# Transformer block: differential attention, pooling branch, top-4-of-32 expert MLP, final layer norm

A Trainium2 kernel in raw Bass, and a series of changes to it. Each change is traced through the code, then its result is given.

The kernel runs five engine programs that order themselves only through semaphores. The first part normalizes the tokens, builds adaptive scales, runs four attention heads and a pooling branch, and then routes each token to four of 32 experts. The expert part walks a table `gtab` of up to 42 groups of at most 384 slots: sync streams weights into six `ring` slots, gpsimd gathers token rows into `xg` and scatter-adds results into `acc_dram`, tensor does the transposes and matmuls in PSUM, and scalar and vector evacuate them. Semaphores such as `x_here`, `xt_psum`, `xt_ready` and `y_ready` rise by a fixed amount per group, some from a seeded start, so each wait names a group and a step. A last loop normalizes `acc_dram` and stores the output.

## The inputs

The reference program's inputs, by name, type and shape:

~~~text
x: float32 [1, 1024, 1024]
c: float32 [1, 1024]
w_ada: float32 [1, 1024, 6144]
b_ada: float32 [1, 6144]
w_in: float32 [1, 1024, 2048]
lambda_q1: float32 [1, 64]
lambda_k1: float32 [1, 64]
lambda_q2: float32 [1, 64]
lambda_k2: float32 [1, 64]
subln_g: float32 [1, 128]
rel_bias: float32 [32, 4]
w_pool: float32 [1, 4, 128, 128]
b_pool: float32 [1, 4, 128]
pool_scale: float32 [1, 512]
w_out: float32 [1, 1024, 1024]
ln1_g: float32 [1, 1024]
ln1_b: float32 [1, 1024]
w_router: float32 [1, 1024, 32]
b_router: float32 [1, 32]
w_gate_up: float32 [1, 32, 1024, 2048]
b_gate_up: float32 [1, 32, 2048]
w_down: float32 [1, 32, 1024, 1024]
b_down: float32 [1, 32, 1024]
ln2_g: float32 [1, 1024]
ln2_b: float32 [1, 1024]
~~~

## The kernel

This version passes the check below. Parts that the changes do not touch are left out, as marked.

~~~python
from contextlib import ExitStack
import concourse.bass as bass
from concourse import mybir
ALU = mybir.AluOpType
ACT = mybir.ActivationFunctionType
F32 = mybir.dt.float32
BF16 = mybir.dt.bfloat16
I32 = mybir.dt.int32
U32 = mybir.dt.uint32
AX = mybir.AxisListType.X
P = 128
D = 1024
S = 1024
KT = D // P
TT = S // P
HEADS = 4
HD = 64
WINDOWS = (2, 4, 8, 16)
PAD = max(WINDOWS)
E = 32
TOPK = 4
SLOTS = 1024
GROUP = 384
WIDTHS = tuple(range(P, GROUP + 1, 32))
MAX_GROUPS = 42
X_PER_BANK = {1: 4, 2: 2, 3: 1}
STEPS_HEAD = 56
GT = 48
CHUNK = 8 * 512
ALPHA = 2.0 ** 0.25
EPS = 1e-5
LIMIT = 7.0
SIG = 1.702
LAM_INIT = 0.2
MASKED = -1.0e30
NEAR = 2 * P
REL = 3 * P
def build(nc, x, cols_in, rows_in, lnrows, rel_bias, bucket_hot, w_ada, w_head, w_u, w_pool,
          w_out, w_router, w_gu, w_dn, b_moe, out):
    bias_dram = nc.dram_tensor("bias_dram", [HEADS, REL], F32, kind="Internal").ap()
    h2_dram = nc.dram_tensor("h2_dram", [2 * S, D], F32, kind="Internal").ap()
    acc_dram = nc.dram_tensor("acc_dram", [2 * S, D], F32, kind="Internal").ap()
    slot_dram = nc.dram_tensor("slot_dram", [E * SLOTS + P, 2], I32, kind="Internal").ap()
    with ExitStack() as ctx:
        def sb(name, shape, dt=F32):
            return ctx.enter_context(nc.sbuf_tensor(name, shape, dt))
        def sem(name):
            return ctx.enter_context(nc.semaphore(name))
# ... lines 49 to 64 left out
        lamv = sb("lamv", [P, 2, HD])
        iog = sb("iog", [1, GT])
        mod = sb("mod", [P, 24])
        st = sb("st", [P, 4, 6])
        mv = sb("mv", [P, 2])
        ln = sb("ln", [P, 4])
        lam = sb("lam", [P, 6])
        sm = sb("sm", [P, 2, 4])
        ss = sb("ss", [P, 3, TT * HEADS])
        cnt16 = sb("cnt16", [P, 2, PAD])
        top = sb("top", [P, TT, 8])
        topi = sb("topi", [P, TT, 8], U32)
        topf = sb("topf", [P, TT, TOPK])
# ... lines 78 to 81 left out
        dest = sb("dest", [P, TT * TOPK])
        desti = sb("desti", [P, TT * TOPK], I32)
        entry = sb("entry", [P, TT, TOPK, 2], I32)
        tokid = sb("tokid", [P, TT], I32)
        gtab = sb("gtab", [1, 7 * GT], I32)
        code_in = sb("code_in", [P, 3, 2], I32)
        code_mid = sb("code_mid", [P, 3, 2], I32)
        code_out = sb("code_out", [P, 3, 2], I32)
        bex = sb("bex", [P, 24])
        bdg = sb("bdg", [P, 8])
        ps = ctx.enter_context(nc.psum_tensor("ps", [P, 8, 512], F32))
        def bank(b, n=1):
            return ps[:, b:b + n, :].rearrange("p b n -> p (b n)")
        X = xarea[:].rearrange("p (t d) -> p t d", t=TT)
# ... lines 96 to 129 left out
        eu = et[:, 2:4, :]
        es = ubuf[:].rearrange("p i n -> p (i n)")[:, 0:4 * GROUP].rearrange("p (i n) -> p i n", i=4)
        esig = es[:, 0:2, :]
        eprod = es[:, 2:4, :]
        wslot = [ring[:, i, :].rearrange("p (k n) -> p k n", k=KT) for i in range(6)]
        zeros = xarea[:, 6 * D:8 * D]
        cols_loaded = sem("cols_loaded")
        small_loaded = sem("small_loaded")
        x_loaded = [sem(f"x_loaded{i}") for i in range(2)]
        ada_loaded = [sem(f"ada_loaded{i}") for i in range(4)]
        wu_loaded = sem("wu_loaded")
        head_loaded = sem("head_loaded")
        wout_loaded = sem("wout_loaded")
# ... lines 143 to 231 left out
        gathered = sem("gathered")
        scattered = sem("scattered")
        x_here = sem("x_here")
        y_added = sem("y_added")
        pool_waited = sem("pool_waited")
        experts_done = sem("experts_done")
        sp_waited = sem("sp_waited")
        pe_left = sem("pe_left")
        acc_loaded = [sem(f"acc_loaded{i}") for i in range(2)]
        fn_ready = sem("fn_ready")
        fg_ready = sem("fg_ready")
        out_ready = sem("out_ready")
        out_stored = [sem(f"out_stored{i}") for i in range(2)]
        block = ctx.enter_context(nc.Block())
        @block.sync
        def _(sp):
            sp.dma_start(cols[:], cols_in).then_inc(cols_loaded, 16)
            for hf in range(2):
                sp.dma_start(X[:, 4 * hf:4 * hf + 4, :],
                             x[hf * 512:hf * 512 + 512, :].rearrange("(t p) d -> p t d", p=P)).then_inc(x_loaded[hf], 16)
            for i in range(4):
                sp.dma_start(ring[:, i, :], w_ada[i]).then_inc(ada_loaded[i], 16)
            sp.dma_start(relb[:], rel_bias).then_inc(small_loaded, 16)
            sp.dma_start(hot, bucket_hot).then_inc(small_loaded, 16)
# ... lines 256 to 260 left out
            sp.wait_ge(ada_psum, 1)
            sp.dma_start(ring[:, 0, :], w_u).then_inc(wu_loaded, 16)
            sp.wait_ge(ada_psum, 2)
            sp.dma_start(ring[:, 1, 0:KT * 384], w_head[0]).then_inc(head_loaded, 16)
            sp.wait_ge(brow_stored, 16)
            band = bass.AP(bias_dram.tensor, 0, [[1, P], [REL, HEADS], [1, NEAR]])
            sp.dma_start(nearup.rearrange("p (h n) -> p h n", h=HEADS), band).then_inc(near_loaded, 16)
            with sp.Fori(1, HEADS) as h:
                sp.wait_ge(qkv_psum, 3 * h)
                sp.dma_start(ring[:, 1, 0:KT * 384],
                             w_head[bass.ds(h, 1)].rearrange("a p n -> (a p) n")).then_inc(head_loaded, 16)
            sp.wait_ge(u_psum, 4)
            sp.dma_start(ring[:, 0, :], w_out[0]).then_inc(wout_loaded, 16)
            sp.wait_ge(qkv_psum, 3 * HEADS)
            sp.dma_start(ring[:, 1, :], w_out[1]).then_inc(wout_loaded, 16)
            sp.wait_ge(on_ready, 1)
            for i in range(2):
                sp.dma_start(ring[:, 2 + i % 2, :], w_ada[4 + i]).then_inc(ada_loaded[2 + i % 2], 16)
            sp.wait_ge(oT_psum, TT)
            sp.dma_start(rows[:], lnrows[0:5].partition_broadcast(P)).then_inc(rows_loaded, 16)
            for i in range(2, 8):
                sp.wait_ge(row_psum, i - 1)
                sp.dma_start(ring[:, 2 + i % 2, :], w_ada[4 + i]).then_inc(ada_loaded[2 + i % 2], 16)
            sp.wait_ge(zero_ready, 1)
            sp.dma_start(slot_dram[0:E * SLOTS, :].rearrange("(p a) c -> p (a c)", p=P), slotpat[:, 0:512]).then_inc(slots_cleared, 16)
            for t in range(TT):
                sp.wait_ge(ax_ready, t + 1)
                sp.dma_start(acc_dram[t * P:(t + 1) * P, :], ax).then_inc(ax_stored, 16)
                sp.wait_ge(h2_ready, t + 1)
                sp.dma_start(h2_dram[t * P:(t + 1) * P, :], h2).then_inc(h2_stored, 16)
# ... lines 291 to 295 left out
            sp.wait_ge(groups_ready, 1)
            with sp.Fori(0, MAX_GROUPS) as g:
                w = sp.value_load(gtab[0:1, bass.ds(g, 1)], min_val=0, max_val=GROUP)
                e = sp.value_load(gtab[0:1, bass.ds(g + 3 * GT, 1)], min_val=0, max_val=E - 1)
                with sp.If(w > 0):
                    for c in range(6):
                        if c == 1:
                            sp.wait_ge(x_here, g + 1)
                            sp.sem_inc(sp_waited, 1)
                        if c < 4:
                            sp.wait_ge(gu_psum, 8 * g + 2 * c + 2)
                        else:
                            sp.wait_ge(dn_psum, 8 * g + 4 * (c - 4) + 4)
                        sp.dma_start(ring[:, c, :],
                                     (w_gu[bass.ds(e, 1), c] if c < 4 else w_dn[bass.ds(e, 1), c - 4])
                                     .rearrange("a p n -> (a p) n")).then_inc(w_loaded[c], 16)
            sp.dma_start(rows[:, 3:5, :], lnrows[5:7].partition_broadcast(P)).then_inc(rows_loaded, 16)
            sp.wait_ge(experts_done, 1)
            def load_acc(t):
                sp.dma_start(tmp[:, t % 2, :], acc_dram[t * P:(t + 1) * P, :]).then_inc(acc_loaded[t % 2], 16)
            load_acc(0)
            load_acc(1)
            for t in range(TT):
                if t + 2 < TT:
                    sp.wait_ge(fn_ready, t + 1)
                    load_acc(t + 2)
                sp.wait_ge(out_ready, t + 1)
                sp.dma_start(out[0, t * P:(t + 1) * P, :], tmp[:, 6 + t % 2, :]).then_inc(out_stored[t % 2], 16)
            for i in range(2):
                sp.wait_ge(out_stored[i], 16 * TT // 2)
        @block.gpsimd
        def _(pool):
            step = [0]
            def link(ins):
                step[0] += 1
                ins.then_inc(pool_step, 1)
                pool.wait_ge(pool_step, step[0])
            link(pool.memset(ident[:], 0.0))
            pool.affine_select(out=ident[:], in_=ident[:], compare_op=ALU.not_equal, fill=1.0, base=0,
# ... lines 335 to 341 left out
            pool.affine_select(out=tri[:], in_=tri[:], compare_op=ALU.is_gt, fill=0.0, base=0,
                               pattern=[[1, P]], channel_multiplier=-1).then_inc(consts, 1)
            pool.iota(iote[:, 0, :], [[1, E]], base=0, channel_multiplier=0, allow_small_or_imprecise_dtypes=True).then_inc(consts, 1)
            pool.iota(iote[:, 1, :], [[SLOTS, E]], base=0, channel_multiplier=0, allow_small_or_imprecise_dtypes=True).then_inc(consts, 1)
            pool.iota(cnt16[:, 0, :], [[1, PAD]], base=1, channel_multiplier=0, allow_small_or_imprecise_dtypes=True).then_inc(consts, 1)
            pool.iota(tokid[:], [[P, TT]], base=0, channel_multiplier=1).then_inc(consts, 1)
            pool.iota(iog[:], [[1, GT]], base=0, channel_multiplier=0, allow_small_or_imprecise_dtypes=True).then_inc(consts, 1)
            pool.wait_ge(on_ready, 1)
            pool.iota(slotpat[:, 512:768], [[1, 256]], base=0, channel_multiplier=256).then_inc(pat_step, 1)
# ... lines 351 to 361 left out
            for j in range(TT * TOPK):
                pool.indirect_dma_start(out=slot_dram, out_offset=bass.IndirectOffsetOnAxis(ap=desti[:, j:j + 1], axis=0),
                                        in_=entry[:, j // TOPK, j % TOPK, :], in_offset=None,
                                        bounds_check=E * SLOTS - 1, oob_is_err=True).then_inc(slots_written, 16)
            pool.wait_ge(slots_written, 16 * TT * TOPK)
            pool.wait_ge(pads_stored, 16 * 8)
            pool.wait_ge(ax_stored, 16 * TT)
            pool.wait_ge(h2_stored, 16 * TT)
            pool.wait_ge(groups_ready, 1)
            def absorb():
                pool.sem_inc(pool_waited, 1)
            def gather(n, blocks, row, total):
                pool.dma_start(code_in[:, 0:blocks, :],
                               slot_dram[bass.ds(row, blocks * P), :].rearrange("(b p) c -> p b c", p=P)).then_inc(codes_loaded, 16)
                pool.wait_ge(codes_loaded, 16 * n + 16)
                pool.wait_ge(xt_psum, 8 * n + 8)
                absorb()
                for b in range(blocks):
                    pool.indirect_dma_start(out=xg[:, b, :], out_offset=None, in_=h2_dram,
                                            in_offset=bass.IndirectOffsetOnAxis(ap=code_in[:, b, 0:1], axis=0),
                                            bounds_check=2 * S - 1, oob_is_err=True).then_inc(gathered, 16)
                pool.wait_ge(gathered, 16 * total)
                pool.sem_inc(x_here, 1)
            pool.sem_inc(xt_psum, 8)
            pool.sem_inc(y_added, 1)
            for n in range(2):
                nb = pool.value_load(gtab[0:1, 5 * GT + n:5 * GT + n + 1], min_val=0, max_val=3)
                total = pool.value_load(gtab[0:1, 6 * GT + n:6 * GT + n + 1], min_val=1, max_val=3 * MAX_GROUPS)
                row = pool.value_load(gtab[0:1, 4 * GT + n:4 * GT + n + 1], min_val=0, max_val=E * SLOTS - 2 * P)
                if n:
                    link(pool.tensor_copy(code_mid[:], code_in[:]))
                for blocks in (1, 2, 3):
                    with pool.If(nb == blocks):
                        gather(n, blocks, row, total)
            with pool.Fori(0, MAX_GROUPS) as g:
                w = pool.value_load(gtab[0:1, bass.ds(g, 1)], min_val=0, max_val=GROUP)
                with pool.If(w > 0):
                    nx = pool.value_load(gtab[0:1, bass.ds(g + 2 * GT, 1)], min_val=0, max_val=4)
                    nb = pool.value_load(gtab[0:1, bass.ds(g + 5 * GT, 1)], min_val=0, max_val=3)
                    total = pool.value_load(gtab[0:1, bass.ds(g + 6 * GT, 1)], min_val=1, max_val=3 * MAX_GROUPS)
                    total_next = pool.value_load(gtab[0:1, bass.ds(g + 2 + 6 * GT, 1)], min_val=1, max_val=3 * MAX_GROUPS)
                    row = pool.value_load(gtab[0:1, bass.ds(g + 2 + 4 * GT, 1)], min_val=0, max_val=E * SLOTS - 2 * P)
                    pool.tensor_copy(code_out[:], code_mid[:]).then_inc(codes_held, 1)
                    pool.wait_ge(codes_held, g + 1)
                    absorb()
                    pool.tensor_copy(code_mid[:], code_in[:]).then_inc(codes_moved, 1)
                    pool.wait_ge(codes_moved, g + 1)
                    absorb()
                    with pool.If(nx == 1):
                        pool.sem_inc(x_here, 1)
                    for blocks in (1, 2, 3):
                        with pool.If(nx == blocks + 1):
                            gather(g + 2, blocks, row, total_next)
                    for blocks in (1, 2, 3):
                        with pool.If(nb == blocks):
                            pool.wait_ge(y_ready, 8 * g + 24)
                            absorb()
                            for b in range(blocks):
                                pool.indirect_dma_start(out=acc_dram, out_offset=bass.IndirectOffsetOnAxis(ap=code_out[:, b, 0:1], axis=0),
                                                        in_=ysb[:, b, :], in_offset=None, bounds_check=2 * S - 1,
                                                        oob_is_err=True, compute_op=ALU.add).then_inc(scattered, 16)
                            pool.wait_ge(scattered, 16 * total)
                            pool.sem_inc(y_added, 1)
                    pool.sem_inc(pool_waited, 1)
            pool.sem_inc(experts_done, 1)
            pool.wait_ge(rows_loaded, 32)
            for t in range(TT):
                pool.wait_ge(fn_ready, t + 1)
                if t >= 2:
                    pool.wait_ge(out_ready, t - 1)
                pool.tensor_tensor(tmp[:, 4 + t % 2, :], tmp[:, 2 + t % 2, :], rows[:, 3, :], ALU.mult).then_inc(fg_ready, 1)
        @block.tensor
        def _(pe):
            mm = nc.tensor.matmul
            tr = nc.tensor.transpose
            pe.wait_ge(small_loaded, 80)
            mm(ps[0:HEADS, 7, 0:REL], relb[:], hot, start=True, stop=True).then_inc(brow_psum, 1)
            pe.wait_ge(silu_ready, 1)
            def ada_cols(c, w, col):
                for ct in range(4):
                    for k in range(KT):
                        last = mm(ps[:, 6, col + ct:col + ct + 1], w[:, k, ct * P:(ct + 1) * P], silu[:, 0, k:k + 1],
                                  start=(k == 0), stop=(k == KT - 1))
                return last
# ... lines 446 to 453 left out
            for hf in range(2):
                pe.wait_ge(xh_ready, 4 * hf + 4)
                for k in range(KT):
                    n = 8 * hf + k
# ... lines 458 to 465 left out
            def pool_map(g):
                pe.wait_ge(pooled_ready, g + 1)
                if g:
                    pe.wait_ge(pool_out, g)
                for hf in range(2):
                    last = mm(ps[:, 4 + hf, :], wpool[:, g, :], ubuf[:, 2, PAD + hf * 512:PAD + hf * 512 + 512], start=True, stop=True)
                last.then_inc(pool_psum, 1)
# ... lines 473 to 502 left out
                def scores(q):
                    kend = (q + 1) * P
                    for m in range(2):
                        if q:
                            pe.wait_ge(p_ready, 16 * h + 16 + 2 * (q - 1) + m + 1)
                        for c in range(0, kend, 512):
                            n = min(512, kend - c)
                            last = mm(ps[:, 2 * m + c // 512, 0:n], qT[m * HD:(m + 1) * HD, q * P:(q + 1) * P],
                                      kT[m * HD:(m + 1) * HD, c:c + n], start=True, stop=True)
                        last.then_inc(s_psum, 1)
                def values(q):
                    pe.wait_ge(a_ready, TT * h + q + 1)
                    for c in range(q + 1):
                        last = tr(ps[:, 4 + c // 4, (c % 4) * P:(c % 4 + 1) * P], pr[:, q % 2, 0, c * P:(c + 1) * P], ident[:])
                    last.then_inc(at_psum, 1)
                    pe.wait_ge(at_ready, TT * h + TT + q + 1)
                    pe.wait_ge(o_ready, TT * h + q + 1)
                    for c in range(q + 1):
                        last = mm(ps[:, 6, 0:P], aT[:, c * P:(c + 1) * P], vv[:, c * P:(c + 1) * P], start=(c == 0), stop=(c == q))
                    last.then_inc(o_psum, 1)
# ... lines 523 to 548 left out
            def router(t):
                pe.wait_ge(h2_ready, t + 1)
                if t:
                    pe.wait_ge(h2T_ready, 2 * t)
                for k in range(KT):
                    last = tr(ps[:, 4 + k // 4, (k % 4) * P:(k % 4 + 1) * P], h2[:, k * P:(k + 1) * P], ident[:])
                    if k % 4 == 3:
                        last.then_inc(h2T_psum, 1)
                pe.wait_ge(h2T_ready, 2 * t + 2)
                for k in range(KT):
                    last = mm(ps[:, 6, t * E:(t + 1) * E], h2T[:, k, :], wrout[:, k, :], start=(k == 0), stop=(k == KT - 1))
                last.then_inc(log_psum, 1)
# ... lines 561 to 577 left out
                    mm(ps[:, 7, t * E:(t + 1) * E], tri[:] if u == t else ones[:], maskb[:, u, :], start=(u == 0), stop=(u == t))
            for u in range(TT):
                last = mm(ps[:, 7, TT * E:TT * E + E], ones[:], maskb[:, u, :], start=(u == 0), stop=(u == TT - 1))
            last.then_inc(rank_psum, 1)
            def turn_x(n, blocks):
                pe.wait_ge(x_here, n + 1)
                per = X_PER_BANK[blocks]
                for r in range(KT // per):
                    if r < 2:
                        pe.wait_ge(y_ready, 8 * n + 7 + r)
                    else:
                        pe.wait_ge(xt_ready, 8 * n + (r - 1) * per)
                    for i in range(per):
                        for b in range(blocks):
                            o = (i * blocks + b) * P
                            last = tr(ps[:, 6 + r % 2, o:o + P], xg[:, b, (r * per + i) * P:(r * per + i + 1) * P], ident[:])
                    last.then_inc(xt_psum, per)
            def gate_up(g, w):
                pe.wait_ge(xt_ready, 8 * g + 8)
                for j in range(KT):
                    c, o = j // 2, (j % 2) * P
                    if j % 2 == 0:
                        pe.wait_ge(w_loaded[c], 16 * g + 16)
                    pe.wait_ge(gu_read, 8 * g + j + 1)
                    for half, b in ((0, 0), (256, 1)):
                        for k in range(KT):
                            last = mm(ps[:, 2 * (j % 2) + b, 0:w], wslot[c][:, k, half + o:half + o + P], xT[:, k, 0:w],
                                      start=(k == 0), stop=(k == KT - 1))
                    last.then_inc(gu_psum, 1)
            def down(g, w):
                blocks = (w + P - 1) // P
                def turn_y(d):
                    pe.wait_ge(yT_ready, 8 * g + 8 + d + 1)
                    if d < 2:
                        pe.wait_ge(xt_ready, 8 * g + 16)
                    else:
                        pe.wait_ge(y_ready, 8 * g + 16 + d - 1)
                    for b in range(blocks):
                        last = tr(ps[:, 6 + d % 2, b * P:(b + 1) * P], yT[:, d % 2, b * P:(b + 1) * P], ident[:])
                    last.then_inc(yt_psum, 1)
                pe.wait_ge(act_ready, 8 * g + 16)
# ... lines 619 to 640 left out
                def widths(ws):
                    for w in ws:
                        with pe.If(wg == w):
                            gate_up(g, w)
                            for blocks in (1, 2, 3):
                                with pe.If(nx == blocks):
                                    turn_x(g + 1, blocks)
                            down(g, w)
                    pe.sem_inc(pe_left, 1)
# ... lines 650 to 658 left out
        def _(act):
            A = nc.scalar.activation
# ... lines 661 to 663 left out
            A(lam[:, 2:4], lam[:, 0:2], ACT.Exp).then_inc(lam_ready, 1)
            def root(n):
                act.wait_ge(var_ready, n + 1)
                A(ln[:, 1:2], ln[:, 0:1], ACT.Sqrt).then_inc(root_ready, 1)
            for t in range(TT):
                root(t)
                act.wait_ge(norm_ready, t + 1)
                A(xh[:, t, :], X[:, t, :], ACT.Identity, bias=ln[:, 3:4], scale=ln[:, 2:3]).then_inc(xh_ready, 1)
            act.wait_ge(mod_ready, 1)
            for n in range(16):
                act.wait_ge(h_psum, n + 1)
                A(hT[:, n % 8, (n // 8) * 512:(n // 8) * 512 + 512], ps[:, 4 + n % 2, :], ACT.Identity,
                  bias=mod[:, n % 8:n % 8 + 1], scale=mod[:, 8 + n % 8:9 + n % 8]).then_inc(h_ready, 1)
            act.sem_inc(p_ready, 16)
            act.sem_inc(at_ready, TT)
            with act.Fori(0, HEADS) as h:
                for j in range(2):
                    act.wait_ge(qkv_psum, 3 * h + j + 1)
                    A((qT, kT)[j], bank(2 * j, 2), ACT.Copy, scale=(HD ** -0.5, 1.0)[j]).then_inc(qk_ready, 1)
                act.wait_ge(qkv_psum, 3 * h + 3)
                A(vv, bank(4, 2), ACT.Copy).then_inc(v_ready, 1)
                def probs(q):
                    kend = (q + 1) * P
                    for m in range(2):
                        act.wait_ge(max_ready, 2 * (TT * h + q) + m + 1)
                        if m == 0:
                            act.wait_ge(at_psum, TT * h + q + 1)
                        A(pr[:, q % 2, m, 0:kend], bank(2 * m, 2)[:, 0:kend], ACT.Exp, bias=sm[:, m, 1:2],
                          accum_out=sm[:, m, 2:3]).then_inc(p_ready, 1)
                def evac(q):
                    act.wait_ge(at_psum, TT * h + q + 1 + 2)
                    A(aT[:, 0:(q + 1) * P], bank(4, 2)[:, 0:(q + 1) * P], ACT.Copy).then_inc(at_ready, 1)
# ... lines 696 to 700 left out
            act.wait_ge(ss_ready, 1)
            A(ss[:, 1, :], ss[:, 0, :], ACT.Sqrt).then_inc(root_ready, 1)
            for t in range(TT):
                root(TT + 2 * t)
                act.wait_ge(norm_ready, TT + 2 * t + 1)
                if t:
                    act.wait_ge(h2_ready, t)
                A(xn, r1, ACT.Identity, bias=ln[:, 3:4], scale=ln[:, 2:3]).then_inc(xn_ready, 1)
                act.wait_ge(x1_ready, t + 1)
                if t:
                    act.wait_ge(ax_stored, 16 * t)
                A(ax, x1, ACT.Copy, scale=ALPHA).then_inc(ax_ready, 1)
                root(TT + 2 * t + 1)
                act.wait_ge(norm_ready, TT + 2 * t + 2)
                A(xn, x1, ACT.Identity, bias=ln[:, 3:4], scale=ln[:, 2:3]).then_inc(xn_ready, 1)
                for b in range(2):
                    act.wait_ge(h2T_psum, 2 * t + b + 1)
# ... lines 718 to 722 left out
            def sigmoids(g, w):
                for j in range(KT):
                    act.wait_ge(g_ready, 8 * g + j + 1)
                    act.wait_ge(act_ready, 8 * g + 8 + j - 1)
                    A(esig[:, j % 2, 0:w], eg[:, j % 2, 0:w], ACT.Sigmoid, scale=SIG).then_inc(esig_ready, 1)
            def move_down(g, w):
                act.wait_ge(bdg_ready, g + 1)
                for d in range(KT):
                    act.wait_ge(dn_psum, 8 * g + 8 + d + 1)
                    act.wait_ge(yt_psum, 8 * g + 8 + d - 1)
                    A(yT[:, d % 2, 0:w], ps[:, 4 + d % 2, 0:w], ACT.Identity, bias=bdg[:, d:d + 1],
                      scale=mod[:, 16 + d:17 + d]).then_inc(yT_ready, 1)
            def load_biases(e):
                act.dma_start(bex[:], b_moe[bass.ds(e, 1)].rearrange("a p n -> (a p) n")).then_inc(bex_loaded, 16)
            act.wait_ge(groups_ready, 1)
            act.wait_ge(yT_cleared, 1)
            load_biases(act.value_load(gtab[0:1, 3 * GT:3 * GT + 1], min_val=0, max_val=E - 1))
            act.sem_inc(act_ready, 8)
            act.sem_inc(yT_ready, 8)
            act.sem_inc(yt_psum, 8)
            with act.Fori(0, MAX_GROUPS) as g:
                nb = act.value_load(gtab[0:1, bass.ds(g + 5 * GT, 1)], min_val=0, max_val=3)
                for blocks in (1, 2, 3):
                    with act.If(nb == blocks):
                        sigmoids(g, blocks * P)
                        act.wait_ge(act_ready, 8 * g + 16)
                        en = act.value_load(gtab[0:1, bass.ds(g + 1 + 3 * GT, 1)], min_val=0, max_val=E - 1)
                        load_biases(en)
                        move_down(g, blocks * P)
                        act.wait_ge(bex_loaded, 16 * g + 32)
                        act.sem_inc(act_step, 1)
            for t in range(TT):
                root(3 * TT + t)
                act.wait_ge(norm_ready, 3 * TT + t + 1)
                if t >= 2:
                    act.wait_ge(fg_ready, t - 1)
                A(tmp[:, 2 + t % 2, :], tmp[:, t % 2, :], ACT.Identity, bias=ln[:, 3:4], scale=ln[:, 2:3]).then_inc(fn_ready, 1)
        @block.vector
        def _(dve):
            V = nc.vector
            step = [0]
            def link(ins):
                step[0] += 1
                ins.then_inc(dve_step, 1)
                dve.wait_ge(dve_step, step[0])
            roots = [0]
            def stats(src, n, first_free=None):
                for i in range(2):
                    ins = V.bn_stats(st[:, i, :], src[:, i * 512:(i + 1) * 512])
                    if i:
                        link(ins)
                    else:
                        ins.then_inc(dve_step, 1)
                        step[0] += 1
                link(V.bn_aggr(mv[:], st[:, 0:2, :].rearrange("p a b -> p (a b)")))
                if first_free:
                    dve.wait_ge(*first_free)
                V.tensor_scalar(ln[:, 0:1], mv[:, 1:2], EPS, None, ALU.add).then_inc(var_ready, 1)
                dve.wait_ge(root_ready, roots[0] + 1)
                roots[0] += 1
                link(V.reciprocal(ln[:, 2:3], ln[:, 1:2]))
                V.scalar_tensor_tensor(out=ln[:, 3:4], in0=mv[:, 0:1], scalar=-1.0, in1=ln[:, 2:3],
                                       op0=ALU.mult, op1=ALU.mult).then_inc(norm_ready, 1)
                dve.wait_ge(norm_ready, n + 1)
            dve.wait_ge(sig_ready, 1)
            V.tensor_tensor(silu[:, 0, :], silu[:, 1, :], cols[:, 0:KT], ALU.mult).then_inc(silu_ready, 1)
# ... lines 789 to 793 left out
            link(V.tensor_copy(brow, ps[0:HEADS, 7, 0:REL]))
            V.tensor_scalar(brow, brow, brow[:, 0:1], None, ALU.subtract).then_inc(brow_ready, 1)
            dve.wait_ge(lam_ready, 1)
            link(V.tensor_tensor(lam[:, 4:5], lam[:, 3:4], lam[:, 2:3], ALU.subtract))
# ... lines 798 to 803 left out
            link(V.tensor_tensor(mod[:, 0:16], ps[:, 6, 0:16], cols[:, 8:24], ALU.add))
            V.tensor_scalar(mod[:, 8:16], mod[:, 8:16], 1.0, None, ALU.add).then_inc(mod_ready, 1)
            dve.wait_ge(flip_psum, 1)
            V.tensor_copy(near[:].rearrange("p h n -> p (h n)"), bank(0, 2)).then_inc(near_ready, 1)
# ... lines 808 to 812 left out
            for g, w in enumerate(WINDOWS):
                dve.wait_ge(u_psum, g + 1)
                ins = V.tensor_copy(ubuf[:, 0, PAD:], bank(2 * (g % 2), 2))
                ins.then_inc(u_ready, 1)
                dve.wait_ge(u_ready, g + 1)
                if g:
# ... lines 819 to 836 left out
            with dve.Fori(0, HEADS) as h:
                inner = [0]
                def hlink(ins):
                    inner[0] += 1
                    ins.then_inc(dve_step, 1)
                    dve.wait_ge(dve_step, loop_base + inner[0] + STEPS_HEAD * h)
                def softmax_max(q):
                    kend = (q + 1) * P
                    nk = min(NEAR, kend)
                    for m in range(2):
                        dve.wait_ge(s_psum, 2 * (TT * h + q) + m + 1)
                        s = bank(2 * m, 2)
                        hlink(V.tensor_tensor(s[:, kend - nk:kend], s[:, kend - nk:kend],
                                              near[:, bass.ds(h, 1), NEAR - nk:].rearrange("p a n -> p (a n)"), ALU.add))
                        hlink(V.tensor_reduce(sm[:, m, 0:1], s[:, 0:kend], AX, ALU.max))
                        V.tensor_scalar(sm[:, m, 1:2], sm[:, m, 0:1], -1.0, None, ALU.mult).then_inc(max_ready, 1)
                def combine(q):
                    kend = (q + 1) * P
                    dve.wait_ge(p_ready, 16 * h + 16 + 2 * q + 2)
                    hlink(V.reciprocal(sm[:, :, 3:4], sm[:, :, 2:3]))
                    hlink(V.tensor_scalar(sm[:, 1, 3:4], sm[:, 1, 3:4], lam[:, 5:6], None, ALU.mult))
                    hlink(V.tensor_scalar(pr[:, q % 2, 0, 0:kend], pr[:, q % 2, 0, 0:kend], sm[:, 0, 3:4], None, ALU.mult))
                    V.scalar_tensor_tensor(out=pr[:, q % 2, 0, 0:kend], in0=pr[:, q % 2, 1, 0:kend], scalar=sm[:, 1, 3:4],
                                           in1=pr[:, q % 2, 0, 0:kend], op0=ALU.mult, op1=ALU.add).then_inc(a_ready, 1)
                def keep(q):
                    dve.wait_ge(o_psum, TT * h + q + 1)
                    V.tensor_scalar(oall[:, q, bass.ds(h, 1), :].rearrange("p a e -> p (a e)"), ps[:, 6, 0:P], 1.0, None,
                                    ALU.mult).then_inc(o_ready, 1)
# ... lines 865 to 899 left out
            for t in range(TT):
                dve.wait_ge(mix_psum, t + 1)
                V.tensor_tensor(r1, bank(2 * (t % 2), 2), rows[:, 0, :], ALU.mult).then_inc(mix_read, 1)
                dve.wait_ge(mix_read, t + 1)
                link(V.scalar_tensor_tensor(out=r1, in0=X[:, t, :], scalar=ALPHA, in1=r1, op0=ALU.mult, op1=ALU.add))
                stats(r1, TT + 2 * t, (xn_ready, 2 * t) if t else None)
                dve.wait_ge(xg_ready, 2 * t + 1)
                V.tensor_tensor(x1, xn, rows[:, 4, :], ALU.add).then_inc(x1_ready, 1)
                dve.wait_ge(x1_ready, t + 1)
                stats(x1, TT + 2 * t + 1, (xn_ready, 2 * t + 1))
                dve.wait_ge(xg_ready, 2 * t + 2)
                if t:
                    dve.wait_ge(h2T_psum, 2 * t)
                    dve.wait_ge(h2_stored, 16 * t)
                V.tensor_tensor(h2, xn, rows[:, 1, :], ALU.add).then_inc(h2_ready, 1)
            V.memset(zeros, 0.0).then_inc(zero_ready, 1)
            dve.wait_ge(log_psum, TT)
# ... lines 917 to 954 left out
            def over_g(v):
                return v.unsqueeze(1).to_broadcast([1, GT, E])
            def over_e(v):
                return v.unsqueeze(2).to_broadcast([1, GT, E])
# ... lines 959 to 974 left out
            gtabf = rows[0:1, 1, 0:7 * GT]
            tab = gtabf.rearrange("p (i g) -> p i g", g=GT)
            link(V.memset(gtabf, 0.0))
            link(V.tensor_copy(tab[:, 0, :], wd))
            link(V.scalar_tensor_tensor(out=tab[:, 1, 0:GT - 1], in0=nb[:, 1:GT], scalar=1.0, in1=act_on[:, 0:GT - 1],
                                        op0=ALU.max, op1=ALU.mult))
            link(V.scalar_tensor_tensor(out=tab[:, 2, 0:GT - 2], in0=nb[:, 2:GT], scalar=1.0, in1=act_on[:, 0:GT - 2],
                                        op0=ALU.add, op1=ALU.mult))
            link(V.tensor_scalar(tab[:, 3, :], eg_, float(E - 1), None, ALU.min))
            link(V.tensor_scalar(r, r, float(GROUP), None, ALU.mult))
            link(V.scalar_tensor_tensor(out=r, in0=tab[:, 3, :], scalar=float(SLOTS), in1=r, op0=ALU.mult, op1=ALU.add))
            link(V.tensor_scalar(tab[:, 4, :], r, float(E * SLOTS - 2 * P), None, ALU.min))
            link(V.tensor_copy(tab[:, 5, :], nb))
            link(V.memset(act_on, 1.0))
            link(V.tensor_tensor_scan(tab[:, 6, :], act_on, nb, 0.0, ALU.mult, ALU.add))
            V.tensor_copy(gtab[:], gtabf).then_inc(groups_ready, 1)
            dve.wait_ge(groups_ready, 1)
            def activate(g, w):
# ... lines 993 to 995 left out
                def finish(j):
                    dve.wait_ge(esig_ready, 8 * g + j + 1)
                    V.tensor_tensor(actT[:, j, 0:w], eprod[:, j % 2, 0:w], esig[:, j % 2, 0:w], ALU.mult).then_inc(act_ready, 1)
# ... lines 999 to 1010 left out
                    dve.wait_ge(eu_step, 8 * g + j + 1)
                    V.tensor_tensor(eprod[:, j % 2, 0:w], eg[:, j % 2, 0:w], eu[:, j % 2, 0:w], ALU.mult).then_inc(prod_step, 1)
                    dve.wait_ge(prod_step, 8 * g + j + 1)
                finish(KT - 1)
            def move_x(n, blocks):
                dve.wait_ge(gu_psum, 8 * n + 8)
                per = X_PER_BANK[blocks]
                for r in range(KT // per):
                    dve.wait_ge(xt_psum, 8 * n + 8 + (r + 1) * per)
                    V.tensor_copy(xT[:, r * per:(r + 1) * per, 0:blocks * P],
                                  ps[:, 6 + r % 2, 0:per * blocks * P].rearrange("p (i n) -> p i n", i=per)).then_inc(xt_ready, per)
            def results(g, blocks):
                dve.wait_ge(codes_held, g + 1)
                dve.wait_ge(y_added, g + 1)
                for d in range(KT):
                    dve.wait_ge(yt_psum, 8 * g + 8 + d + 1)
                    V.tensor_tensor(ysb[:, 0:blocks, d * P:(d + 1) * P],
                                    ps[:, 6 + d % 2, 0:blocks * P].rearrange("p (b n) -> p b n", n=P),
                                    code_out[:, 0:blocks, 1:2].bitcast(F32).to_broadcast([P, blocks, P]), ALU.mult).then_inc(y_ready, 1)
            dve.sem_inc(gu_read, 2)
            dve.sem_inc(y_ready, 16)
# ... lines 1032 to 1042 left out
                    with dve.If(nx == blocks):
                        move_x(g + 1, blocks)
                for blocks in (1, 2, 3):
                    with dve.If(nb == blocks):
                        results(g, blocks)
            dve.wait_ge(rows_loaded, 32)
            for t in range(TT):
                dve.wait_ge(acc_loaded[t % 2], 16 * (t // 2 + 1))
                stats(tmp[:, t % 2, :], 3 * TT + t, (fn_ready, t) if t else None)
                dve.wait_ge(fg_ready, t + 1)
                if t >= 2:
                    dve.wait_ge(out_stored[t % 2], 16 * (t // 2))
                V.tensor_tensor(tmp[:, 6 + t % 2, :], tmp[:, 4 + t % 2, :], rows[:, 4, :], ALU.add).then_inc(out_ready, 1)
def buckets():
    import math
    import numpy as np
    rel = np.arange(REL) - (NEAR - 1)
    n = np.abs(rel)
    large = 8 + (np.log(np.maximum(n, 1).astype(np.float32) / np.float32(8)) / np.float32(math.log(16.0))
                 * np.float32(8)).astype(np.int32)
    bucket = (rel > 0) * 16 + np.where(n < 8, n, np.minimum(large, 15))
    hot = np.zeros((32, REL), np.float32)
    hot[bucket, np.arange(REL)] = 1.0
    return hot
def kernel(**inputs):
# ... lines 1068 to 1071 left out
    def columns(v):
        return v.reshape(-1, P).T
    def tiles(w, n):
        k, m = w.shape
        return w.reshape(k // P, P, m // n, n).transpose(2, 1, 0, 3).reshape(m // n, P, k // P * n)
# ... lines 1077 to 1103 left out
    args = [nc.dram_tensor(k, v.shape, mybir.dt.from_np(v.dtype), kind="ExternalInput").ap() for k, v in arrays.items()]
    out = nc.dram_tensor("out_0_dram", (1, S, D), F32, kind="ExternalOutput").ap()
# ... lines 1106 to 1109 left out
~~~

## The check

Each version is built for the chip and then run in the instruction-level simulator with its race detector on. The run must end, and the outputs must be finite and agree with the reference within bounds. A version can fail by a data race (a PSUM bank conflict among them), a semaphore race, a deadlock, NaN or inf, wrong values, a read of memory that it has not written, or a refusal by the build. The simulator fills memory that was never written with NaN and refuses most reads of bytes that still belong to an earlier tile.

## Change 1, to the kernel above

~~~diff
--- before.py
+++ after.py
@@ -29,6 +29,7 @@
 CHUNK = 8 * 512
 ALPHA = 2.0 ** 0.25
 EPS = 1e-5
+FIN_POOL = (1, 3, 5, 7)
 LIMIT = 7.0
 SIG = 1.702
 LAM_INIT = 0.2
@@ -68,6 +69,9 @@
         st = sb("st", [P, 4, 6])
         mv = sb("mv", [P, 2])
         ln = sb("ln", [P, 4])
+        fst = sb("fst", [P, TT, 2, 6])
+        fmv = sb("fmv", [P, TT, 2])
+        fln = sb("fln", [P, 4, TT])
         lam = sb("lam", [P, 6])
         sm = sb("sm", [P, 2, 4])
         ss = sb("ss", [P, 3, TT * HEADS])
@@ -133,6 +137,7 @@
         eprod = es[:, 2:4, :]
         wslot = [ring[:, i, :].rearrange("p (k n) -> p k n", k=KT) for i in range(6)]
         zeros = xarea[:, 6 * D:8 * D]
+        fin = ring[:, 0:2, :].rearrange("p a n -> p (a n)").rearrange("p (t d) -> p t d", t=TT)
         cols_loaded = sem("cols_loaded")
         small_loaded = sem("small_loaded")
         x_loaded = [sem(f"x_loaded{i}") for i in range(2)]
@@ -238,6 +243,9 @@
         sp_waited = sem("sp_waited")
         pe_left = sem("pe_left")
         acc_loaded = [sem(f"acc_loaded{i}") for i in range(2)]
+        fvar_ready = sem("fvar_ready")
+        froot_ready = sem("froot_ready")
+        fnorm_ready = sem("fnorm_ready")
         fn_ready = sem("fn_ready")
         fg_ready = sem("fg_ready")
         out_ready = sem("out_ready")
@@ -311,16 +319,12 @@
                                      .rearrange("a p n -> (a p) n")).then_inc(w_loaded[c], 16)
             sp.dma_start(rows[:, 3:5, :], lnrows[5:7].partition_broadcast(P)).then_inc(rows_loaded, 16)
             sp.wait_ge(experts_done, 1)
-            def load_acc(t):
-                sp.dma_start(tmp[:, t % 2, :], acc_dram[t * P:(t + 1) * P, :]).then_inc(acc_loaded[t % 2], 16)
-            load_acc(0)
-            load_acc(1)
+            for i in range(TT // 2):
+                sp.dma_start(fin[:, 2 * i:2 * i + 2, :],
+                             acc_dram[2 * i * P:(2 * i + 2) * P, :].rearrange("(t p) d -> p t d", p=P)).then_inc(acc_loaded[i % 2], 16)
             for t in range(TT):
-                if t + 2 < TT:
-                    sp.wait_ge(fn_ready, t + 1)
-                    load_acc(t + 2)
                 sp.wait_ge(out_ready, t + 1)
-                sp.dma_start(out[0, t * P:(t + 1) * P, :], tmp[:, 6 + t % 2, :]).then_inc(out_stored[t % 2], 16)
+                sp.dma_start(out[0, t * P:(t + 1) * P, :], fin[:, t, :]).then_inc(out_stored[t % 2], 16)
             for i in range(2):
                 sp.wait_ge(out_stored[i], 16 * TT // 2)
         @block.gpsimd
@@ -425,11 +429,9 @@
                     pool.sem_inc(pool_waited, 1)
             pool.sem_inc(experts_done, 1)
             pool.wait_ge(rows_loaded, 32)
-            for t in range(TT):
+            for t in FIN_POOL:
                 pool.wait_ge(fn_ready, t + 1)
-                if t >= 2:
-                    pool.wait_ge(out_ready, t - 1)
-                pool.tensor_tensor(tmp[:, 4 + t % 2, :], tmp[:, 2 + t % 2, :], rows[:, 3, :], ALU.mult).then_inc(fg_ready, 1)
+                pool.tensor_tensor(fin[:, t, :], fin[:, t, :], rows[:, 3, :], ALU.mult).then_inc(fg_ready, 1)
         @block.tensor
         def _(pe):
             mm = nc.tensor.matmul
@@ -751,12 +753,12 @@
                         move_down(g, blocks * P)
                         act.wait_ge(bex_loaded, 16 * g + 32)
                         act.sem_inc(act_step, 1)
-            for t in range(TT):
-                root(3 * TT + t)
-                act.wait_ge(norm_ready, 3 * TT + t + 1)
-                if t >= 2:
-                    act.wait_ge(fg_ready, t - 1)
-                A(tmp[:, 2 + t % 2, :], tmp[:, t % 2, :], ACT.Identity, bias=ln[:, 3:4], scale=ln[:, 2:3]).then_inc(fn_ready, 1)
+            for hf in range(2):
+                act.wait_ge(fvar_ready, hf + 1)
+                A(fln[:, 1, 4 * hf:4 * hf + 4], fln[:, 0, 4 * hf:4 * hf + 4], ACT.Sqrt).then_inc(froot_ready, 1)
+                act.wait_ge(fnorm_ready, hf + 1)
+                for t in range(4 * hf, 4 * hf + 4):
+                    A(fin[:, t, :], fin[:, t, :], ACT.Identity, bias=fln[:, 3, t:t + 1], scale=fln[:, 2, t:t + 1]).then_inc(fn_ready, 1)
         @block.vector
         def _(dve):
             V = nc.vector
@@ -1046,13 +1048,35 @@
                     with dve.If(nb == blocks):
                         results(g, blocks)
             dve.wait_ge(rows_loaded, 32)
+            for hf in range(2):
+                for t in range(4 * hf, 4 * hf + 4):
+                    if t % 2 == 0:
+                        dve.wait_ge(acc_loaded[(t // 2) % 2], 16 * (t // 4 + 1))
+                    for i in range(2):
+                        ins = V.bn_stats(fst[:, t, i, :], fin[:, t, i * 512:(i + 1) * 512])
+                        if t % 4 < 3 or i == 0:
+                            step[0] += 1
+                            ins.then_inc(dve_step, 1)
+                link(ins)
+                for t in range(4 * hf, 4 * hf + 4):
+                    ins = V.bn_aggr(fmv[:, t, :], fst[:, t, :, :].rearrange("p a b -> p (a b)"))
+                    if t % 4 < 3:
+                        step[0] += 1
+                        ins.then_inc(dve_step, 1)
+                link(ins)
+                part = slice(4 * hf, 4 * hf + 4)
+                V.tensor_scalar(fln[:, 0, part], fmv[:, part, 1], EPS, None, ALU.add).then_inc(fvar_ready, 1)
+                dve.wait_ge(froot_ready, hf + 1)
+                link(V.reciprocal(fln[:, 2, part], fln[:, 1, part]))
+                V.scalar_tensor_tensor(out=fln[:, 3, part], in0=fmv[:, part, 0], scalar=-1.0, in1=fln[:, 2, part],
+                                       op0=ALU.mult, op1=ALU.mult).then_inc(fnorm_ready, 1)
             for t in range(TT):
-                dve.wait_ge(acc_loaded[t % 2], 16 * (t // 2 + 1))
-                stats(tmp[:, t % 2, :], 3 * TT + t, (fn_ready, t) if t else None)
-                dve.wait_ge(fg_ready, t + 1)
-                if t >= 2:
-                    dve.wait_ge(out_stored[t % 2], 16 * (t // 2))
-                V.tensor_tensor(tmp[:, 6 + t % 2, :], tmp[:, 4 + t % 2, :], rows[:, 4, :], ALU.add).then_inc(out_ready, 1)
+                if t in FIN_POOL:
+                    dve.wait_ge(fg_ready, FIN_POOL.index(t) + 1)
+                else:
+                    dve.wait_ge(fn_ready, t + 1)
+                    link(V.tensor_tensor(fin[:, t, :], fin[:, t, :], rows[:, 3, :], ALU.mult))
+                V.tensor_tensor(fin[:, t, :], fin[:, t, :], rows[:, 4, :], ALU.add).then_inc(out_ready, 1)
 def buckets():
     import math
     import numpy as np
~~~

The final normalization now loads `acc_dram` in four two-tile DMAs into `fin`, a view of `ring`, batches its statistics by half, and splits the scaling between gpsimd and vector. Two things are to be checked: whether each `acc_loaded` wait proves that the very tiles about to be read have landed, and whether `ring` slots 0 and 1 are free of expert weights when `fin` is filled.

SP issues the four loads of `fin` with no wait between them. `.then_inc(acc_loaded[i % 2], 16)` gives `acc_loaded[0]` to i = 0 (tiles 0, 1) and to i = 2 (tiles 4, 5). At t = 0 vector waits for `16 * (t // 4 + 1)` = 16 while 32 increments are on their way. The Trainium skill (DMA: Bandwidth & Descriptors) says that up to 16 engines post a DMA's increments independently, and that two DMAs in flight on one semaphore can fill each other's count. Engines done with both loads can make 16 while another still owes part of tile 0, which `V.bn_stats` then reads. At t = 2, i = 1 and 3 do the same to `acc_loaded[1]`.

SP starts these loads after `experts_done`, which follows pool's whole loop. Each scatter there waited for `y_ready` at `8 * g + 24`, 16 seeded plus 8 per `results`. Those rest on transposes that PE issues after `gate_up` has read slots 0 and 1, and matmuls complete in program order. The slots are free, but the `acc_loaded[0]` wait is a semaphore race.

Verdict: it fails with a semaphore race.

Result: the version failed with a semaphore race.

~~~text
SemaphoreRace: DVE (I-8600) waits for semaphore $213 acc_loaded0 >= 16, which can be met by SP (I-243) (incremented it to 16) and also by SP (I-245) (incremented it to 32): on hardware the wait may pass after either.
~~~

## Change 2, to the kernel above

~~~diff
--- before.py
+++ after.py
@@ -235,7 +235,6 @@
         y_added = sem("y_added")
         pool_waited = sem("pool_waited")
         experts_done = sem("experts_done")
-        sp_waited = sem("sp_waited")
         pe_left = sem("pe_left")
         acc_loaded = [sem(f"acc_loaded{i}") for i in range(2)]
         fn_ready = sem("fn_ready")
@@ -299,9 +298,6 @@
                 e = sp.value_load(gtab[0:1, bass.ds(g + 3 * GT, 1)], min_val=0, max_val=E - 1)
                 with sp.If(w > 0):
                     for c in range(6):
-                        if c == 1:
-                            sp.wait_ge(x_here, g + 1)
-                            sp.sem_inc(sp_waited, 1)
                         if c < 4:
                             sp.wait_ge(gu_psum, 8 * g + 2 * c + 2)
                         else:
@@ -395,34 +391,33 @@
                         gather(n, blocks, row, total)
             with pool.Fori(0, MAX_GROUPS) as g:
                 w = pool.value_load(gtab[0:1, bass.ds(g, 1)], min_val=0, max_val=GROUP)
+                nx = pool.value_load(gtab[0:1, bass.ds(g + 2 * GT, 1)], min_val=0, max_val=4)
+                nb = pool.value_load(gtab[0:1, bass.ds(g + 5 * GT, 1)], min_val=0, max_val=3)
+                total = pool.value_load(gtab[0:1, bass.ds(g + 6 * GT, 1)], min_val=1, max_val=3 * MAX_GROUPS)
+                total_next = pool.value_load(gtab[0:1, bass.ds(g + 2 + 6 * GT, 1)], min_val=1, max_val=3 * MAX_GROUPS)
+                row = pool.value_load(gtab[0:1, bass.ds(g + 2 + 4 * GT, 1)], min_val=0, max_val=E * SLOTS - 2 * P)
                 with pool.If(w > 0):
-                    nx = pool.value_load(gtab[0:1, bass.ds(g + 2 * GT, 1)], min_val=0, max_val=4)
-                    nb = pool.value_load(gtab[0:1, bass.ds(g + 5 * GT, 1)], min_val=0, max_val=3)
-                    total = pool.value_load(gtab[0:1, bass.ds(g + 6 * GT, 1)], min_val=1, max_val=3 * MAX_GROUPS)
-                    total_next = pool.value_load(gtab[0:1, bass.ds(g + 2 + 6 * GT, 1)], min_val=1, max_val=3 * MAX_GROUPS)
-                    row = pool.value_load(gtab[0:1, bass.ds(g + 2 + 4 * GT, 1)], min_val=0, max_val=E * SLOTS - 2 * P)
                     pool.tensor_copy(code_out[:], code_mid[:]).then_inc(codes_held, 1)
                     pool.wait_ge(codes_held, g + 1)
                     absorb()
                     pool.tensor_copy(code_mid[:], code_in[:]).then_inc(codes_moved, 1)
                     pool.wait_ge(codes_moved, g + 1)
                     absorb()
-                    with pool.If(nx == 1):
-                        pool.sem_inc(x_here, 1)
-                    for blocks in (1, 2, 3):
-                        with pool.If(nx == blocks + 1):
-                            gather(g + 2, blocks, row, total_next)
-                    for blocks in (1, 2, 3):
-                        with pool.If(nb == blocks):
-                            pool.wait_ge(y_ready, 8 * g + 24)
-                            absorb()
-                            for b in range(blocks):
-                                pool.indirect_dma_start(out=acc_dram, out_offset=bass.IndirectOffsetOnAxis(ap=code_out[:, b, 0:1], axis=0),
-                                                        in_=ysb[:, b, :], in_offset=None, bounds_check=2 * S - 1,
-                                                        oob_is_err=True, compute_op=ALU.add).then_inc(scattered, 16)
-                            pool.wait_ge(scattered, 16 * total)
-                            pool.sem_inc(y_added, 1)
-                    pool.sem_inc(pool_waited, 1)
+                with pool.If(nx == 1):
+                    pool.sem_inc(x_here, 1)
+                for blocks in (1, 2, 3):
+                    with pool.If(nx == blocks + 1):
+                        gather(g + 2, blocks, row, total_next)
+                for blocks in (1, 2, 3):
+                    with pool.If(nb == blocks):
+                        pool.wait_ge(y_ready, 8 * g + 24)
+                        absorb()
+                        for b in range(blocks):
+                            pool.indirect_dma_start(out=acc_dram, out_offset=bass.IndirectOffsetOnAxis(ap=code_out[:, b, 0:1], axis=0),
+                                                    in_=ysb[:, b, :], in_offset=None, bounds_check=2 * S - 1,
+                                                    oob_is_err=True, compute_op=ALU.add).then_inc(scattered, 16)
+                        pool.wait_ge(scattered, 16 * total)
+                        pool.sem_inc(y_added, 1)
             pool.sem_inc(experts_done, 1)
             pool.wait_ge(rows_loaded, 32)
             for t in range(TT):
@@ -609,7 +604,7 @@
                 def turn_y(d):
                     pe.wait_ge(yT_ready, 8 * g + 8 + d + 1)
                     if d < 2:
-                        pe.wait_ge(xt_ready, 8 * g + 16)
+                        pe.wait_ge(xt_ready, 8 * g + 8 + 7 + d)
                     else:
                         pe.wait_ge(y_ready, 8 * g + 16 + d - 1)
                     for b in range(blocks):
@@ -742,11 +737,11 @@
             act.sem_inc(yt_psum, 8)
             with act.Fori(0, MAX_GROUPS) as g:
                 nb = act.value_load(gtab[0:1, bass.ds(g + 5 * GT, 1)], min_val=0, max_val=3)
+                en = act.value_load(gtab[0:1, bass.ds(g + 1 + 3 * GT, 1)], min_val=0, max_val=E - 1)
                 for blocks in (1, 2, 3):
                     with act.If(nb == blocks):
                         sigmoids(g, blocks * P)
                         act.wait_ge(act_ready, 8 * g + 16)
-                        en = act.value_load(gtab[0:1, bass.ds(g + 1 + 3 * GT, 1)], min_val=0, max_val=E - 1)
                         load_biases(en)
                         move_down(g, blocks * P)
                         act.wait_ge(bex_loaded, 16 * g + 32)
~~~

The change drops the sync engine's `x_here` wait, hoists table reads and most gpsimd branches out of `w > 0`, and lowers a wait in `turn_y`. Two things are to be checked: whether `nx` and `nb` select no work for an inactive group, and whether `xt_ready` at `8 * g + 8 + 7 + d` means `move_x` has finished with bank `6 + d` for every block count.

Row 2 of the table is `nb[:, 2:GT]` plus 1, times `act_on`. With `act_on` 0 for an inactive group `nx` is 0, and pool's branches ask for 1 or for 2 to 4. `nb` is row 5, and the scatter asks for 1 to 3; act's loop selects on that same `nb` with no test of `w`, so an inactive group holds 0. The hoisted reads end at g = 41, entry 43 of 48; `row` and `en` are clipped by `ALU.min`. An inactive group only reads the table.

`move_x(g + 1, blocks)` starts with `xt_ready` at 8g + 8 and adds `per` with each copy. For 3 blocks `per` is 1: copy 6 (bank 6) brings 8g + 15 and copy 7 (bank 7) 8g + 16, the waits of d = 0 and 1. For 2 blocks the counts are 8g + 10, 12, 14, 16, and for 1 block 8g + 12 and 16, so both waits need the last copy.

SP's slot loads keep their `gu_psum` and `dn_psum` waits, and `turn_x` keeps its own `x_here` wait.

Verdict: it passes the check.

Result: the version passed the check.

## Change 3, on top of change 2

~~~diff
--- before.py
+++ after.py
@@ -235,6 +235,7 @@
         y_added = sem("y_added")
         pool_waited = sem("pool_waited")
         experts_done = sem("experts_done")
+        sp_waited = sem("sp_waited")
         pe_left = sem("pe_left")
         acc_loaded = [sem(f"acc_loaded{i}") for i in range(2)]
         fn_ready = sem("fn_ready")
@@ -298,6 +299,9 @@
                 e = sp.value_load(gtab[0:1, bass.ds(g + 3 * GT, 1)], min_val=0, max_val=E - 1)
                 with sp.If(w > 0):
                     for c in range(6):
+                        if c == 1:
+                            sp.wait_ge(x_here, g + 1)
+                            sp.sem_inc(sp_waited, 1)
                         if c < 4:
                             sp.wait_ge(gu_psum, 8 * g + 2 * c + 2)
                         else:
@@ -380,34 +384,27 @@
                 pool.sem_inc(x_here, 1)
             pool.sem_inc(xt_psum, 8)
             pool.sem_inc(y_added, 1)
-            for n in range(2):
-                nb = pool.value_load(gtab[0:1, 5 * GT + n:5 * GT + n + 1], min_val=0, max_val=3)
-                total = pool.value_load(gtab[0:1, 6 * GT + n:6 * GT + n + 1], min_val=1, max_val=3 * MAX_GROUPS)
-                row = pool.value_load(gtab[0:1, 4 * GT + n:4 * GT + n + 1], min_val=0, max_val=E * SLOTS - 2 * P)
-                if n:
-                    link(pool.tensor_copy(code_mid[:], code_in[:]))
-                for blocks in (1, 2, 3):
-                    with pool.If(nb == blocks):
-                        gather(n, blocks, row, total)
+            nb0 = pool.value_load(gtab[0:1, 5 * GT:5 * GT + 1], min_val=0, max_val=3)
+            row0 = pool.value_load(gtab[0:1, 4 * GT:4 * GT + 1], min_val=0, max_val=E * SLOTS - 2 * P)
+            for blocks in (1, 2, 3):
+                with pool.If(nb0 == blocks):
+                    gather(0, blocks, row0, blocks)
             with pool.Fori(0, MAX_GROUPS) as g:
                 w = pool.value_load(gtab[0:1, bass.ds(g, 1)], min_val=0, max_val=GROUP)
                 nx = pool.value_load(gtab[0:1, bass.ds(g + 2 * GT, 1)], min_val=0, max_val=4)
                 nb = pool.value_load(gtab[0:1, bass.ds(g + 5 * GT, 1)], min_val=0, max_val=3)
                 total = pool.value_load(gtab[0:1, bass.ds(g + 6 * GT, 1)], min_val=1, max_val=3 * MAX_GROUPS)
-                total_next = pool.value_load(gtab[0:1, bass.ds(g + 2 + 6 * GT, 1)], min_val=1, max_val=3 * MAX_GROUPS)
-                row = pool.value_load(gtab[0:1, bass.ds(g + 2 + 4 * GT, 1)], min_val=0, max_val=E * SLOTS - 2 * P)
+                total_next = pool.value_load(gtab[0:1, bass.ds(g + 1 + 6 * GT, 1)], min_val=1, max_val=3 * MAX_GROUPS)
+                row = pool.value_load(gtab[0:1, bass.ds(g + 1 + 4 * GT, 1)], min_val=0, max_val=E * SLOTS - 2 * P)
                 with pool.If(w > 0):
-                    pool.tensor_copy(code_out[:], code_mid[:]).then_inc(codes_held, 1)
+                    pool.tensor_copy(code_out[:], code_in[:]).then_inc(codes_held, 1)
                     pool.wait_ge(codes_held, g + 1)
-                    absorb()
-                    pool.tensor_copy(code_mid[:], code_in[:]).then_inc(codes_moved, 1)
-                    pool.wait_ge(codes_moved, g + 1)
                     absorb()
                 with pool.If(nx == 1):
                     pool.sem_inc(x_here, 1)
                 for blocks in (1, 2, 3):
                     with pool.If(nx == blocks + 1):
-                        gather(g + 2, blocks, row, total_next)
+                        gather(g + 1, blocks, row, total_next)
                 for blocks in (1, 2, 3):
                     with pool.If(nb == blocks):
                         pool.wait_ge(y_ready, 8 * g + 24)
@@ -604,7 +601,7 @@
                 def turn_y(d):
                     pe.wait_ge(yT_ready, 8 * g + 8 + d + 1)
                     if d < 2:
-                        pe.wait_ge(xt_ready, 8 * g + 8 + 7 + d)
+                        pe.wait_ge(xt_ready, 8 * g + 16)
                     else:
                         pe.wait_ge(y_ready, 8 * g + 16 + d - 1)
                     for b in range(blocks):
@@ -737,11 +734,11 @@
             act.sem_inc(yt_psum, 8)
             with act.Fori(0, MAX_GROUPS) as g:
                 nb = act.value_load(gtab[0:1, bass.ds(g + 5 * GT, 1)], min_val=0, max_val=3)
-                en = act.value_load(gtab[0:1, bass.ds(g + 1 + 3 * GT, 1)], min_val=0, max_val=E - 1)
                 for blocks in (1, 2, 3):
                     with act.If(nb == blocks):
                         sigmoids(g, blocks * P)
                         act.wait_ge(act_ready, 8 * g + 16)
+                        en = act.value_load(gtab[0:1, bass.ds(g + 1 + 3 * GT, 1)], min_val=0, max_val=E - 1)
                         load_biases(en)
                         move_down(g, blocks * P)
                         act.wait_ge(bex_loaded, 16 * g + 32)
~~~

The change gathers one group ahead instead of two, bypasses `code_mid`, and restores the sync engine's `x_here` wait and the later `turn_y` wait. Two things are to be checked: whether `code_in` is held in `code_out` before `gather` reloads it, and whether the `nx` read from `gtab` carries the block count of the group whose `row` and `total_next` are passed to `gather`.

`pool.tensor_copy(code_out[:], code_in[:])` raises `codes_held`, and pool waits for g + 1 before any branch reaches `gather`, whose DMA rewrites `code_in`. The codes are held in time.

`row` and `total_next` are read at g + 1, but `nx` comes from `tab[:, 2, 0:GT - 2]`, built on `nb[:, 2:GT]`: the block count of group g + 2. Pool has then issued nb[0] and nb[2] to nb[g + 2] DMAs, while `pool.wait_ge(gathered, 16 * total)` counts nb[0] to nb[g + 1]. Issued minus awaited is nb[g + 2] - nb[1]: a negative value would leave the wait unmet, a positive one leaves increments that it does not count. The 4096 routed pairs average 128 per expert, one block, so uneven routing mixes one and two blocks. With counts 3, 1, 2, `gather(1, ...)` brings the total to five DMAs, 80 increments, and waits for 64. Sixteen engines post independently, so the uncounted DMA's increments can satisfy the wait before an awaited block has landed in `xg`: a semaphore race.

A second fault comes on the last active trip but one: `nx` is 1, so the last group is never gathered. With at least 11 groups of mixed counts, a miscount comes first.

Verdict: it fails with a semaphore race.

Result: the version failed with a semaphore race.

~~~text
SemaphoreRace: Pool (I-683) waits for semaphore $205 gathered >= 48, which can be met by Pool (I-676) (incremented it to 48) and also by Pool (I-679) (incremented it to 64): on hardware the wait may pass after either.
~~~

## Change 4, to the kernel above

~~~diff
--- before.py
+++ after.py
@@ -299,9 +299,6 @@
                 e = sp.value_load(gtab[0:1, bass.ds(g + 3 * GT, 1)], min_val=0, max_val=E - 1)
                 with sp.If(w > 0):
                     for c in range(6):
-                        if c == 1:
-                            sp.wait_ge(x_here, g + 1)
-                            sp.sem_inc(sp_waited, 1)
                         if c < 4:
                             sp.wait_ge(gu_psum, 8 * g + 2 * c + 2)
                         else:
~~~

The change removes the sync engine's per-group wait on `x_here`, with its `sp_waited` increment, before the load of weight slot 1. Two things are to be checked: whether the `gu_psum` and `dn_psum` waits alone keep each `ring` slot from being refilled before the tensor engine has finished reading it, and whether no other engine's progress or ordering rests on the removed wait or on `sp_waited`.

`move_x(0, ...)` must pass `dve.wait_ge(gu_psum, 8 * n + 8)` before `gate_up(0, w)`, which waits for `xt_ready` 8; so `gu_psum` starts at 8 and gains 8 per group. SP's `8 * g + 2 * c + 2` is then step j = 2c + 1 of group g - 1, the last with `c = j // 2`. The increment rides on that step's last matmul, and the Trainium skill (TensorE: Matmul & The Clock Gate) has MATMULs complete in program order, so slot c has been read. For c = 4 and 5, `dn_psum` at 8g + 4 and 8g + 8 is the fourth and eighth step of group g - 1, by act's count `8 * g + 8 + d + 1`. At g = 0 the seeds pass these waits, and `sp.wait_ge(groups_ready, 1)` holds SP behind vector's `log_psum` wait, so the earlier matmuls that read `ring` are done. None of this uses `x_here`.

`x_here` counts gathers into `xg` and the trips without one, and `turn_x` waits for n + 1 itself before reading it. The loads that may now precede a gather write only `ring`, and `gate_up` still takes slots 0 to 3 through `w_loaded[c]` at 16g + 16, one load in flight per slot. `sp_waited` only recorded that SP had passed its own wait. Each reader keeps its own wait, with unchanged counts.

Verdict: it passes the check.

Result: the version passed the check.
